# A change to a kernel

A Trainium2 kernel in raw Bass. Each change is traced through the code before it is run; then its result is given, and at the end why.

## The inputs

From the reference program:

~~~python
D_MODEL = 1024
BATCH = 1
SEQ = 256
DEPTH = 2
CHUNK = 64
D_MIX = D_MODEL
GM_WIDTH = D_MIX // 2
GM_HEADS = 8
GM_HEAD_DIM = GM_WIDTH // GM_HEADS
GM_BLOCK = 128
SB_WIDTH = D_MIX - GM_WIDTH
SB_HEADS = 8
SB_HEAD_DIM = SB_WIDTH // SB_HEADS
SB_BLOCK = 128
IN_COLS = 2 * GM_WIDTH + 3 * SB_WIDTH
PEER_HEADS = 8
PEER_QUERY_DIM = 256
PEER_HALF = PEER_QUERY_DIM // 2
N_KEYS = 128
N_EXPERTS = N_KEYS * N_KEYS
PEER_TOPK = 16
PEER_BLOCK = 128
ADA_SCALE = 0.5
EPS = 1e-6
N_EVEN = (DEPTH + 1) // 2
N_ODD = DEPTH // 2
D_FF = 2816
FFN_RES = 0.5
NORM_EPS = 1e-6
POOL_WINDOWS = (2, 4, 8, 16)
N_POOL_GROUPS = 4
POOL_WIDTH = D_MODEL // 2
POOL_GROUP = POOL_WIDTH // N_POOL_GROUPS
CONV_WIDTH = D_MODEL // 2
CONV_KERNEL = 31
AB_IN = POOL_WIDTH + 2 * CONV_WIDTH
AB_OUT = POOL_WIDTH + CONV_WIDTH
N_HEADS = 16
HEAD_DIM = 64
ATTN_WIDTH = N_HEADS * HEAD_DIM
N_IDX_HEADS = 8
IDX_DIM = 64
TOPK_MAX = 256
Q_BLOCK = 128
C_IN = sum(C_SPLITS)
REL_BUCKETS = 32
REL_MAX_DIST = 128
def setup_inputs(seed=0):
    out = dict(first_inputs(seed))
    for name, value in second_inputs(seed + 1).items():
        if name != "x":
            out[name + "_2"] = value
    for name, value in third_inputs(seed + 2).items():
        if name != "x":
            out[name + "_3"] = value
    return out
def setup_inputs(seed=0):
    import zlib
    import numpy as np
    out = dict(_drawn_inputs(seed))
    spreads = {}
    factors = {'d_skip_3': 2.758}
    for name, (base, spread) in spreads.items():
        noise = np.random.default_rng([zlib.crc32(name.encode()), seed]).standard_normal(out[name].shape)
        drawn = base * np.exp(spread * noise) if base else spread * noise
        out[name] = __import__('jax').numpy.asarray(drawn.astype(out[name].dtype))
    for name, factor in factors.items():
        out[name] = (out[name] * factor).astype(out[name].dtype)
    return out
~~~

## The kernel

This version passes the check below. Parts that the changes do not touch are left out, as marked.

~~~python
from collections import namedtuple
from contextlib import ExitStack, contextmanager
import math
import numpy as np
import concourse.bass as bass
from concourse import mybir
ALU = mybir.AluOpType
ACT = mybir.ActivationFunctionType
AX = mybir.AxisListType
F32 = mybir.dt.float32
F32R = mybir.dt.float32r
I32 = mybir.dt.int32
# ... lines 13 to 30 left out
TOPK = 16
# ... lines 32 to 35 left out
PAIR = 2
URING = 10
VRING = 10
NDIAG = 12
VLAG = 8
TAIL = 40
# ... lines 42 to 49 left out
def shape_constants():
    i = np.arange(P)
    eye = np.eye(P)
    before = i[:, None] < i[None, :]
    upto = i[:, None] <= i[None, :]
    strict3 = np.concatenate([before, np.ones((P, P)), before], 1)
    count = np.minimum(np.arange(SEQ)[None] + 1, np.array([2, 4, 8, 16])[:, None])
# ... lines 57 to 64 left out
    parts = {
# ... lines 66 to 76 left out
        "invcount": np.tile((1.0 / count[:, :16]).reshape(1, -1), (P, 1)),
# ... lines 78 to 93 left out
class Program:
# ... lines 95 to 115 left out
        self.after = table("after")
# ... lines 117 to 146 left out
    def col(self, name, j=0):
        for g, rows in enumerate(PARAM_GROUPS):
            at = 0
            for n, count in rows:
                if n == name:
                    return self.prm[:, g, at + j:at + count]
                at += count
        raise KeyError(name)
    def plan(self):
# ... lines 156 to 182 left out
        for l in range(2):
            stages += [(f"mix_in{l}", lin(a["w_in"][l], full(2560))),
                       (f"mix_out{l}", lin(a["w_out"][l], full(D))),
                       (f"peer_q{l}", lin(a["peer_wq"][l], full(2048)))]
# ... lines 187 to 247 left out
    def sum_side(self, ve, count):
        for n in range(self.side_taken, self.side_taken + count):
# ... lines 250 to 258 left out
        self.side_taken += count
# ... lines 260 to 269 left out
    def place_side(self, ctx, count):
        self.side_ring = self.sb("ada_ring", [P, SIDE_RING, SIDE_COLS], ctx=ctx)
        self.side_acc = self.sb("ada_sums", [P, 6, D], ctx=ctx)
        self.side_end += count
# ... lines 274 to 279 left out
    def stage(self, names, weights=None, side=None):
# ... lines 281 to 286 left out
        with nc.Block(no_gpsimd_drain=True) as block:
# ... lines 288 to 290 left out
            if weights or side is not None:
                @block.sync
                def _(sp):
                    self.load_weights(sp, weights, side)
            yield block, namedtuple("StageSemaphores", names)(*mine[:len(names)])
    def norm_vector(self, ve, S, scale, shift, between=None):
# ... lines 297 to 311 left out
    def norm_tensor(self, pe, S, src=None):
# ... lines 313 to 343 left out
    def project(self, pe, S, jobs, actT, kts, first=0):
# ... lines 345 to 371 left out
    def load_constants(self):
        nc, a = self.nc, self.a
        with ExitStack() as ctx, self.stage("rows turned turned_out") as (block, S):
# ... lines 375 to 378 left out
            for g, group in enumerate(PARAM_GROUPS):
                at = 0
                for name, count in group:
                    src = a[name]
                    flat = src.rearrange(" ".join("abc"[:len(src.shape)]) + " -> (" + " ".join("abc"[:len(src.shape)]) + ")")
                    dmas.append((rows[at:at + count, g, :], flat.rearrange("(r p) -> r p", p=P)))
                    at += count
# ... lines 386 to 427 left out
    def ffn(self, name, gain=None, layer_norm=None):
        nc = self.nc
        with ExitStack() as ctx, self.stage(
# ... lines 431 to 448 left out
            def count(n, i, per):
# ... lines 450 to 457 left out
            def up(pe, c, i, parity, half, head=False):
                pe.wait_ge(S.w_lo, count(c + 1, i, 3 * WINDOWS))
# ... lines 460 to 468 left out
            def turn(pe, s, i, parity):
                pe.wait_ge(S.hid_ready, count(s + 1, i, WINDOWS))
# ... lines 471 to 475 left out
            def down(pe, s, c, i, first=False):
                pe.wait_ge(S.w_lo, count(c + 1, i, 3 * WINDOWS))
                pe.wait_ge(S.hid_lo, count(s + 1, i, WINDOWS))
# ... lines 479 to 516 left out
            def _(act):
                def hi(c, i=None):
                    act.wait_ge(self.w_landed[(base + c) % RING], landed(c, i))
                    if c >= SPLIT:
                        act.wait_ge(self.w_used, count(base + c - SPLIT + 1, i, 3 * WINDOWS))
                    nc.scalar.copy(halves(c)[0], self.ring[:, (base + c) % RING, :]).then_inc(S.w_hi, 1)
                def silu_step(s, i, used):
                    act.wait_ge(self.w_used, count(base + used, i, 3 * WINDOWS))
# ... lines 525 to 533 left out
                def hid_hi(s, i):
                    act.wait_ge(S.hid_turned, count(s + 1, i, WINDOWS))
# ... lines 536 to 573 left out
            def _(ve):
                def lo(c, i=None):
                    ve.wait_ge(S.w_hi, count(c + 1, i, 3 * WINDOWS))
                    slot = self.ring[:, (base + c) % RING, :]
                    nc.vector.tensor_tensor(halves(c)[1], slot, halves(c)[0], ALU.subtract).then_inc(S.w_lo, 1)
                def window(s, i):
                    ve.wait_ge(S.silu_done, count(s + 1, i, WINDOWS))
# ... lines 581 to 591 left out
                    ve.wait_ge(S.hid_hi, count(s + 1, i, WINDOWS))
# ... lines 593 to 718 left out
    def mixer(self, l):
        nc, a = self.nc, self.a
        with ExitStack() as ctx:
# ... lines 722 to 732 left out
            with self.stage("n_ms n_rstd n_xn n_tr n_hT p_free0 p_free1", f"mix_in{l}", side=2 * group) as (block, S):
# ... lines 734 to 754 left out
                def _(ve):
# ... lines 756 to 761 left out
                    for j, dst, scale in ((2, QT, 0.125), (3, KT_, 1.0)):
                        count = left * 5 // 8 if j == 2 else left // 2
                        self.sum_side(ve, count)
                        left -= count
# ... lines 766 to 773 left out
            with ExitStack() as inner, self.stage("scores sp keep summed expo att pv wT wT_out v_ms v_rstd v_hat gated gated_out gate_sum gate_out ada_sum",
# ... lines 775 to 843 left out
                def _(act):
# ... lines 845 to 852 left out
                    def weights(h):
# ... lines 854 to 860 left out
                    for h in range(HEADS):
                        if h + 2 < HEADS:
                            log_keep(h + 2)
                        weights(h)
# ... lines 865 to 994 left out
    def peer(self, l):
        nc, a = self.nc, self.a
        with ExitStack() as ctx:
# ... lines 998 to 1019 left out
            shifted = self.sb("gate_shifted", [P, PAIR, TOPK], ctx=ctx)
# ... lines 1021 to 1026 left out
            slots = len(item_of)
            def column(n):
                p = item_of[n]
                return TOPK * work[p][1] + n - start[p]
            def columns(p):
                return slice(TOPK * work[p][1], TOPK * (work[p][1] + work[p][2]))
            tail = [n for n in range(slots - TAIL, slots) if n % 3 == 2]
            summed = [n for n in range(slots) if n not in tail]
            def top16(values, indices, src, n):
                for half in range(2):
                    c = slice(8 * half, 8 * half + 8)
                    for i in range(n):
                        nc.vector.max(values[:, i, c], src[:, i, :])
                    nc.vector.drain()
                    yield
                    for i in range(n):
                        nc.vector.max_index(indices[:, i, c], values[:, i, c], src[:, i, :])
                    nc.vector.drain()
                    yield
                    if half == 0:
                        for i in range(n):
                            nc.vector.match_replace(src[:, i, :], values[:, i, c], src[:, i, :], TAKEN)
                        nc.vector.drain()
                        yield
            def lists(p):
                b, h, heads = work[p]
                n = 2 * heads
                yield from top16(v16, i16, SC[:, b, 2 * h:2 * h + n], n)
                nc.vector.tensor_copy(i16f[:, 0:n], i16[:, 0:n])
                v = v16[:, 0:n].rearrange("p (h s) k -> p s h k", s=2)
                full = [P, heads, TOPK, TOPK]
                nc.vector.tensor_tensor(cand[:, 0:heads].rearrange("p h (x y) -> p h x y", x=TOPK),
                                        v[:, 0].unsqueeze(3).to_broadcast(full), v[:, 1].unsqueeze(2).to_broadcast(full), ALU.add)
                nc.vector.drain()
                yield
            def pairs(ve, S, p):
                b, h, heads = work[p]
                full = [P, heads, TOPK, TOPK]
                r = slice(0, heads)
                yield from top16(ts, tp, cand, heads)
                if p > 0:
                    ve.wait_ge(S.expd, p)
                nc.vector.tensor_tensor(shifted[:, r], ts[:, r], ts[:, r, 0:1].to_broadcast([P, heads, TOPK]),
                                        ALU.subtract).then_inc(S.shifted, 1)
                nc.vector.tensor_scalar(part[:, 0, r], tp[:, r], 4, None, ALU.logical_shift_right)
                nc.vector.tensor_scalar(part[:, 1, r], tp[:, r], 15, None, ALU.bitwise_and)
                nc.vector.drain()
                nc.vector.tensor_copy(partf[:, :, r], part[:, :, r])
                nc.vector.drain()
                yield
                idx = i16f[:, 0:2 * heads].rearrange("p (h s) k -> p s h k", s=2)
                for s in range(2):
                    nc.vector.tensor_tensor(pick[:, r], partf[:, s, r].unsqueeze(3).to_broadcast(full),
                                            self.iota16.unsqueeze(1).unsqueeze(1).to_broadcast(full), ALU.is_equal)
                    nc.vector.drain()
                    yield
                    nc.vector.tensor_tensor(pick[:, r], pick[:, r], idx[:, s].unsqueeze(2).to_broadcast(full), ALU.mult)
                    nc.vector.drain()
                    yield
                    nc.vector.tensor_reduce(found[:, s, r], pick[:, r], AX.X, ALU.add)
                    nc.vector.drain()
                    yield
                i = slice(0, TOPK * heads)
                nc.vector.scalar_tensor_tensor(idf[:, i], found[:, 0, r].rearrange("p h k -> p (h k)"), float(P),
                                               found[:, 1, r].rearrange("p h k -> p (h k)"), ALU.mult, ALU.add)
                nc.vector.drain()
                nc.vector.tensor_scalar(E[:, b, columns(p)], idf[:, i], float(l * P * P), None, ALU.add).then_inc(S.ids, 1)
            def gates(ve, S, p):
                b, h, heads = work[p]
                ve.wait_ge(S.expd, p + 1)
                g = G[:, b, columns(p)].rearrange("p (h k) -> p h k", h=heads)
                r = slice(0, heads)
                nc.vector.tensor_reduce(sums[:, r], g, AX.X, ALU.add)
                nc.vector.drain()
                nc.vector.reciprocal(rsum[:, r], sums[:, r])
                nc.vector.drain()
                nc.vector.tensor_tensor(g, g, rsum[:, r].unsqueeze(2).to_broadcast([P, heads, TOPK]), ALU.mult)
                nc.vector.drain()
            def exponentials(act, S, p):
                b, h, heads = work[p]
                act.wait_ge(S.shifted, p + 1)
                nc.scalar.activation(G[:, b, columns(p)], shifted[:, 0:heads].rearrange("p h k -> p (h k)"),
# ... lines 1109 to 1115 stand in the diff
                acc = QT[:, 0].rearrange("p t n -> p (t n)")
                rest = QT[:, 1].rearrange("p t n -> p (t n)")
                spare = self.xn[:].rearrange("p b d -> p (b d)")
                dots, wts = spare[:, 0:P], spare[:, P:2 * P]
                pace = spare[:, 2 * P:4 * P]
                diag = spare[:, 4 * P:].rearrange("p (d n) -> p d n", n=P)
                shift = self.mod[:, 3 * KT:4 * KT]
                parts = HEADS // PAIR
                H = [self.PS[:, 6:8, :].rearrange("p h n -> p (h n)"), self.PS[:, 4:6, :].rearrange("p h n -> p (h n)")]
                used = l * -(-len(summed) // 2)
                def slot_landed(sem, ring, m):
                    return sem[m % ring], 16 * (m // ring + 1)
                def collected(b, h):
                    return b + 1 + (2 * h if h < 2 else 2 * (h // 2) + 2)
                @block.tensor
                def _(pe):
                    def scores(j, first, last):
                        for b in range(NB):
                            for i in range(first, last):
                                ins = nc.tensor.matmul(self.PS[:, 4 + b, i * P:(i + 1) * P],
                                                       QT[:, j % 2, i, b * P:(b + 1) * P], keysT[:, i % 2, :],
                                                       start=True, stop=True)
                            ins.then_inc(S.scores, 1)
                    def back(b):
                        for k in range(KT):
                            ins = nc.tensor.transpose(H[b][:, k * P:(k + 1) * P], self.hT[:, k, b * P:(b + 1) * P], self.ident)
                        ins.then_inc(S.back, 1)
                    self.norm_tensor(pe, S)
                    pe.wait_ge(side, 32)
                    for i in range(2):
                        ins = nc.tensor.transpose(self.PS[:, 3, i * P:(i + 1) * P], keys[:, i, :], self.ident)
                    ins.then_inc(S.keysT, 1)
                    pe.wait_ge(S.n_hT, self.N_HT)
                    wq = [self.take(pe).rearrange("p (k n) -> p k n", k=4) for _ in range(2)]
                    for e in range(2):
                        for k in range(KT):
                            for t in range(2):
                                c = (2 * e + t) * P
                                ins = nc.tensor.matmul(self.PS[:, e, t * SEQ:(t + 1) * SEQ], wq[k // 4][:, k % 4, c:c + P],
                                                       self.hT[:, k, :], start=(k == 0 and t == 0), stop=(k == KT - 1),
                                                       skip_group_check=True)
                        if e == 0:
                            ins.then_inc(S.half, 1)
                            back(0)
                            pe.wait_ge(S.keysT_out, 1)
                        else:
                            ins.then_inc(self.w_used, 2)
                        pe.wait_ge(S.queries, e + 1)
                        scores(0, 2 * e, 2 * e + 2)
                    for j in range(1, parts):
                        self.project(pe, S, [("F", 512)], self.hT, KT, first=j)
                        pe.wait_ge(S.queries, j + 2)
                        pe.wait_ge(S.score_out, 2 * j + 2)
                        scores(j, 0, LISTS)
                    pe.wait_ge(S.score_out, 2 * parts + 2)
                    back(1)
                    pe.wait_ge(S.p_free0, 4)
                    pe.wait_ge(S.p_free1, 4)
                    for r, n in enumerate(summed):
                        b, m = work[item_of[n]][0], l * slots + n
                        if r % 2 == 0:
                            pe.wait_ge(S.diag, r // 2 + 1)
                        pe.wait_ge(*slot_landed(self.v_landed, VRING, m))
                        for h in range(2):
                            ins = nc.tensor.matmul(self.PS[:, 2 * b + h, :], diag[:, r % NDIAG, :],
                                                   rowsV[:, m % VRING, h * BANK:(h + 1) * BANK],
                                                   start=(n % (slots // NB) == 0),
                                                   stop=(n == slots // NB - 1 or n == summed[-1]), skip_group_check=True)
                        if r % 2 == 1 or r == len(summed) - 1:
                            ins.then_inc(self.v_used, 1)
                @block.scalar
                def _(act):
                    for i, name in enumerate(("peer_k1", "peer_k2")):
                        act.dma_start(keys[:, i, :], a[name][l]).then_inc(side, 16)
                    self.norm_scalar(act, S, self.modA[:, 1, :], shift)
                    def queries(j, e):
                        nc.scalar.copy(QT[:, j % 2, 2 * e:2 * e + 2, :].rearrange("p t n -> p (t n)"),
                                       self.bank(j, e)).then_inc(self.freed(S, j), 1)
                    def collect(j, first, last, count):
                        for b in range(NB):
                            act.wait_ge(S.scores, count + b + 1)
# ... lines 1197 to 1199 left out
                    queries(0, 0)
                    nc.scalar.drain().then_inc(S.queries, 1)
                    collect(0, 0, 2, 0)
                    self.leave(act, 0)
                    queries(0, 1)
                    nc.scalar.drain().then_inc(S.queries, 1)
                    collect(0, 2, 4, 2)
                    exponentials(act, S, 0)
                    for j in range(1, parts):
# ... lines 1209 to 1211 left out
                        for e in range(2):
                            queries(j, e)
                        nc.scalar.drain().then_inc(S.queries, 1)
# ... lines 1215 to 1217 left out
                    for p, (b, h, heads) in enumerate(work):
                        c = columns(p)
                        act.wait_ge(S.dots, p + 1)
                        nc.scalar.activation(wts[:, c], dots[:, c], ACT.Gelu_apprx_tanh).then_inc(S.gelu, 1)
                        act.wait_ge(S.weights, p + 1)
                        for n in range(start[p], start[p] + TOPK * heads):
                            if n not in tail:
                                r = summed.index(n)
                                if r >= NDIAG and r % 2 == 0:
                                    act.wait_ge(self.v_used, used + (r + 2 - NDIAG) // 2)
                                ins = nc.scalar.activation(diag[:, r % NDIAG, :], self.ident, ACT.Copy,
                                                           scale=wts[:, column(n):column(n) + 1])
                                if r % 2 == 1 or r == len(summed) - 1:
                                    ins.then_inc(S.diag, 1)
                            if n == start[p] + TOPK - 1 and p + 2 < len(work):
                                exponentials(act, S, p + 2)
                @block.vector
                def _(ve):
                    def weigh(p):
                        c = columns(p)
                        ve.wait_ge(S.gelu, p + 1)
                        nc.vector.tensor_tensor(wts[:, c], wts[:, c], G[:, work[p][0], c], ALU.mult)
                        nc.vector.drain().then_inc(S.weights, 1)
                    def products(p, ahead):
                        b, h, heads = work[p]
                        size = TOPK * heads
                        for i in range(size):
                            n = start[p] + i
                            m, e = l * slots + n, column(n)
                            ve.wait_ge(*slot_landed(self.u_landed, URING, m))
                            ins = nc.vector.tensor_tensor_reduce(rowsU[:, m % URING, :], rowsU[:, m % URING, :], H[b], 1.0, 0.0, ALU.mult,
                                                                 ALU.add, dots[:, e:e + 1])
                            if i % 2 == 1:
                                ins.then_inc(self.u_used, 1)
                            if i == 1 and p > 0:
                                weigh(p - 1)
                            if i == size - 4:
                                gates(ve, S, p)
                            for _ in range(3 - heads):
                                next(ahead, None)
                        nc.vector.drain().then_inc(S.dots, 1)
                    def choose(p):
                        b, h, heads = work[p]
                        ve.wait_ge(S.score_out, collected(b, h + heads - 1))
                        yield from lists(p)
                        yield from pairs(ve, S, p)
                    def residual(b):
                        sums = self.PS[:, 2 * b:2 * b + 2, :]
                        pair = acc.rearrange("p (h n) -> p h n", h=2)
                        ve.wait_ge(self.v_used, used + -(-sum(n < (b + 1) * slots // NB for n in summed) // 2))
                        if b == 1:
                            nc.vector.tensor_tensor(rest.rearrange("p (h n) -> p h n", h=2), sums,
                                                    rest.rearrange("p (h n) -> p h n", h=2), ALU.add)
                            nc.vector.drain()
                            nc.vector.tensor_tensor(acc, rest, self.gate[:, 1, :], ALU.mult)
                        else:
                            nc.vector.tensor_tensor(pair, sums, self.gate[:, 1, :].rearrange("p (h n) -> p h n", h=2), ALU.mult)
                        nc.vector.drain()
                        nc.vector.tensor_tensor(self.X[:, b, :], self.X[:, b, :], acc, ALU.add)
                        nc.vector.drain()
                    self.norm_vector(ve, S, self.modA[:, 1, :], shift)
                    ve.wait_ge(S.keysT, 1)
                    nc.vector.tensor_copy(keysT[:].rearrange("p i n -> p (i n)"), self.PS[:, 3, 0:2 * P]).then_inc(S.keysT_out, 1)
                    for _ in choose(0):
                        pass
                    for p, (b, h, heads) in enumerate(work):
                        if h == 0:
                            ve.wait_ge(S.back, b + 1)
                        products(p, choose(p + 1) if p + 1 < len(work) else iter(()))
                        if p == 6:
                            residual(0)
                    weigh(len(work) - 1)
                    for i, n in enumerate(tail):
                        m, e = l * slots + n, column(n)
                        ve.wait_ge(*slot_landed(self.v_landed, VRING, m))
                        row = rowsV[:, m % VRING, :]
                        if i == 0:
                            ins = nc.vector.tensor_scalar(rest, row, wts[:, e:e + 1], None, ALU.mult)
                        else:
                            ins = nc.vector.scalar_tensor_tensor(rest, row, wts[:, e:e + 1], rest, ALU.mult, ALU.add)
                        ins.then_inc(S.tail, 1)
                        nc.vector.drain()
                    residual(1)
                @block.gpsimd
                def _(pool):
                    def gather(n, table, rows, ring, landed):
                        m = l * slots + n
# ... lines 1305 to 1311 stand in the diff
                        if m + 2 > URING:
# ... lines 1313 to 1321 stand in the diff
                        if any(i in tail for i in before):
# ... lines 1323 to 1339 stand in the diff
        with ExitStack() as ctx:
            u = self.sb("pool_u", [P, 4, 16 + SEQ], ctx=ctx)
            val = self.sb("conv_value", [P, 4, SEQ], ctx=ctx)
            z = self.sb("conv_z", [P, 4, PAD + SEQ], ctx=ctx)
            YT = self.sb("pool_conv_yT", [P, KT, SEQ], ctx=ctx)
            sig = self.sb("conv_sigmoid", [P, 4, SEQ], ctx=ctx)
            pw = self.sb("pool_w", [P, 4, P], ctx=ctx)
            side = nc.alloc_semaphore("pool_w_landed")
            gain = self.col("mix_norm_2")[:, 0:KT]
            with self.stage("n_ms n_rstd n_xn n_tr n_hT p_free0 p_free1 sig", "ab_in") as (block, S):
                @block.tensor
                def _(pe):
                    self.norm_tensor(pe, S)
                    pe.wait_ge(S.n_hT, self.N_HT)
                    self.project(pe, S, [("F", 512)] * 3, self.hT, KT)
                @block.scalar
                def _(act):
                    act.dma_start(pw[:], a["pool_w_2"][0].rearrange("g c d -> c g d")).then_inc(side, 16)
                    self.norm_scalar(act, S, gain, None)
                    self.leave(act, 2)
                    for e in range(2):
                        nc.scalar.activation(sig[:, 2 * e:2 * e + 2, :].rearrange("p t n -> p (t n)"), self.bank(2, e),
                                             ACT.Sigmoid).then_inc(S.sig, 1)
                @block.vector
                def _(ve):
                    nc.vector.memset(u[:, :, 0:16], 0.0)
                    nc.vector.memset(z[:, :, 0:PAD], 0.0)
                    self.norm_vector(ve, S, gain, None)
                    for j, dst in ((0, u[:, :, 16:]), (1, val[:])):
                        self.leave(ve, j)
                        for e in range(2):
                            nc.vector.tensor_copy(dst[:, 2 * e:2 * e + 2, :],
                                                  self.bank(j, e).rearrange("p (t n) -> p t n", t=2)).then_inc(self.freed(S, j), 1)
                    nc.vector.drain()
                    ve.wait_ge(S.sig, 2)
                    nc.vector.tensor_tensor(z[:, :, PAD:], val[:], sig[:], ALU.mult)
                @block.gpsimd
                def _(pool):
                    self.norm_gpsimd(pool, S)
            with self.stage("diag conv_pe pool_in pool_mm pool_out mean_mm centred var_mm c_var c_rstd c_diag c_spread zn conv_out sq") as (block, S):
                W = 16 + SEQ
                s2 = self.sb("sum2", [P, 4, W], ctx=ctx)
                s4 = self.sb("sum4", [P, 4, W], ctx=ctx)
                diff = self.sb("pool_diff", [P, 4, SEQ], ctx=ctx)
                conv = self.sb("conv_out", [P, 4, SEQ], ctx=ctx)
                NDIAG = 8
                diag = self.sb("tap_diag", [P, NDIAG, P], ctx=ctx)
                row = self.sb("chan_rows", [P, SEQ], ctx=ctx)
                sq = sig
                taps = self.col("conv_w_2").rearrange("p (j c) -> p j c", c=4)
                bias = self.col("conv_b_2")
                @block.scalar
                def _(act):
                    n = 0
                    for c in (2, 3):
                        for j in range(KERN):
                            if n >= NDIAG:
                                act.wait_ge(S.conv_pe, n - NDIAG + 1)
                            nc.scalar.activation(diag[:, n % NDIAG, :], self.ident, ACT.Copy, scale=taps[:, j, c:c + 1]).then_inc(S.diag, 1)
                            n += 1
                        act.wait_ge(S.conv_pe, n)
                        nc.scalar.activation(conv[:, c, :], self.PS[:, c - 2, 0:SEQ], ACT.Identity, bias=bias[:, c:c + 1]).then_inc(S.conv_out, 1)
                    g, b = self.col("conv_ln_g_2"), self.col("conv_ln_b_2")
                    act.wait_ge(S.zn, 1)
                    for c in range(4):
                        nc.scalar.activation(YT[:, 4 + c, :], conv[:, c, :], ACT.Silu, bias=b[:, c:c + 1], scale=g[:, c:c + 1])
                @block.tensor
                def _(pe):
                    n = 0
                    for c in (2, 3):
                        for j in range(KERN):
                            pe.wait_ge(S.diag, n + 1)
                            nc.tensor.matmul(self.PS[:, c - 2, 0:SEQ], diag[:, n % NDIAG, :], z[:, c, j:j + SEQ],
                                             start=(j == 0), stop=(j == KERN - 1)).then_inc(S.conv_pe, 1)
                            n += 1
                        if c == 2:
                            pe.wait_ge(side, 16)
                            pe.wait_ge(S.pool_in, 1)
                            for g in range(4):
                                ins = nc.tensor.matmul(self.PS[:, 2 + g // 2, (g % 2) * SEQ:(g % 2 + 1) * SEQ], pw[:, g, :], diff[:, g, :],
# ... lines 1420 to 1432 left out
                    for b in range(NB):
                        ins = nc.tensor.matmul(self.PS[:, 6, b * P:(b + 1) * P], self.ones, diag[:, b, :], start=True, stop=True)
                    ins.then_inc(S.c_spread, 1)
                @block.vector
                def _(ve):
# ... lines 1438 to 1476 left out
                    for b in range(NB):
                        ins = nc.vector.tensor_scalar(diag[:, b, :], self.ident, self.rstd[:, b:b + 1], None, ALU.mult)
# ... lines 1479 to 1748 left out
    def mamba(self, ctx, YS, QT):
        nc, a = self.nc, self.a
        XS = self.sb("ssm_x", [P, NB, SSM_D], ctx=ctx)
        with ExitStack() as scan:
# ... lines 1753 to 1866 left out
            with ExitStack() as inner, self.stage(
# ... lines 1868 to 1957 left out
                def _(ve):
# ... lines 1959 to 1961 left out
                    def weights(n):
# ... lines 1963 to 1981 left out
                    weights(0)
                    for n in range(len(work)):
                        if n + 1 < len(work):
                            weights(n + 1)
# ... lines 1986 to 2194 left out
~~~

## The check

Each version is built for the chip and then run in the instruction-level simulator with its race detector on. The run must end, and the outputs must be finite and agree with the reference within bounds. A version can fail by a data race, a semaphore race, a deadlock, NaN or inf, wrong values, a read of memory that it has not written, or a refusal by the build. The simulator fills memory that was never written with NaN and refuses most reads of bytes that still belong to an earlier tile.

## Change 1, to the kernel above

~~~diff
--- before.py
+++ after.py
@@ -1109,7 +1109,7 @@
                                      ACT.Exp).then_inc(S.expd, 1)
             with self.stage(
                     "n_ms n_rstd n_xn n_tr n_hT p_free0 p_free1 back keysT keysT_out half scores score_out "
-                    "queries shifted expd ids dots gelu weights diag tail", f"peer_q{l}") as (block, S):
+                    "queries shifted expd ids dots gelu weights diag tail paced", f"peer_q{l}") as (block, S):
                 QT = self.sb("peer_qT", [P, 2, LISTS, SEQ], ctx=ctx)
                 rowsU = self.sb("u_rows", [P, URING, D], ctx=ctx)
                 rowsV = self.sb("v_rows", [P, VRING, D], ctx=ctx)
@@ -1305,7 +1305,7 @@
                         pool.indirect_dma_start(rows[:, m % ring, :], None, a[table].rearrange("l n d -> (l n) d"),
                                                 bass.IndirectOffsetOnAxis(ap=E[:, work[item_of[n]][0], column(n):column(n) + 1], axis=0)
                                                 ).then_inc(landed[m % ring], 16)
-                    def gather_u(n):
+                    def gather_u(n, v):
                         m = l * slots + n
                         if n == start[item_of[n]]:
                             pool.wait_ge(S.ids, item_of[n] + 1)
@@ -1313,9 +1313,12 @@
                             pool.wait_ge(self.u_used, (m + 2 - URING) // 2)
                         for i in range(2):
                             gather(n + i, "peer_u", rowsU, URING, self.u_landed)
-                        nc.gpsimd.memset(pace, 0.0)
-                        nc.gpsimd.drain()
-                    def gather_v(n):
+                        pause(n // 2 + v // 2)
+                    def pause(count):
+                        if count > 0:
+                            pool.wait_ge(S.paced, count)
+                        nc.gpsimd.memset(pace, 0.0).then_inc(S.paced, 1)
+                    def gather_v(n, u):
                         before = [i for i in (n - VRING, n + 1 - VRING) if i >= 0]
                         if any(i in summed for i in before):
                             pool.wait_ge(self.v_used, used + summed.index(max(i for i in before if i in summed)) // 2 + 1)
@@ -1323,17 +1326,16 @@
                             pool.wait_ge(S.tail, 1 + tail.index(max(i for i in before if i in tail)))
                         for i in range(2):
                             gather(n + i, "peer_v", rowsV, VRING, self.v_landed)
-                        nc.gpsimd.memset(pace, 0.0)
-                        nc.gpsimd.drain()
+                        pause(u // 2 + n // 2)
                     self.norm_gpsimd(pool, S)
                     v = 0
                     for n in range(0, slots, 2):
-                        gather_u(n)
+                        gather_u(n, v)
                         if n + 2 >= start[item_of[v]] + TOPK * work[item_of[v]][2] + VLAG:
-                            gather_v(v)
+                            gather_v(v, n + 2)
                             v += 2
                     for v in range(v, slots, 2):
-                        gather_v(v)
+                        gather_v(v, slots)
     def pool_conv(self):
         nc, a = self.nc, self.a
         PAD = KERN - 1
~~~

### Trace

1. The diff, hunk by hunk.
 - Hunk 1 adds the stage semaphore `paced` as the 23rd name of the peer stage.
 - Hunk 2 gives `gather_u` a second argument `v`.
 - Hunk 3 replaces `memset(pace)` plus `drain()` in `gather_u` by `pause(n // 2 + v // 2)`. It defines `pause`, which waits on `S.paced`, sets `pace` to zero and increments `S.paced`. `gather_v` gains `u`.
 - Hunk 4 replaces the same pair in `gather_v` by `pause(u // 2 + n // 2)` and passes the counts at three call sites.
 - The memory touched is `pace`, columns 256 to 511 of `self.xn` seen flat. Rings, PSUM and gather indices are unaltered.

2. Do the counts equal the pauses already issued?
 - Each call of either gather function issues one pause. `for n in range(0, slots, 2)` calls `gather_u` at each trip, so n // 2 u-pauses precede it, and `v += 2` follows each v call, so v // 2 v-pauses precede it.
 - First trip: n=0, v=0, so count is 0. `if count > 0` skips the wait, and the memset takes `paced` to 1.
 - Second trip: n=2, v=0, so count is 1, which the first memset supplies. Value becomes 2.
 - First v call, with u = n+2: at n=22, v=0, there were 12 u-pauses, numbered for n=0 to 22. The wait is 24 // 2 + 0 = 12, exact.
 - Next u call: n=24, v=2 gives 12 + 1 = 13, exact.
 - Tail loop: `gather_v(v, slots)` gives slots // 2 + v // 2. All u calls are done, v // 2 v calls are done, and the next trip is one higher. Exact to the end.

3. Is the name `v` read before it is set? `v = 0` stands before the loop, and `gather_u(n, v)` passes it as an argument. The tail loop `for v in range(v, slots, 2)` evaluates its start once. Both are sound Python. `gather_v(n, u)` uses `n` as the v index, which is how the call passes it.

4. Can a wait hang? Every wait in `pause` is for a memset issued earlier on the same queue, and a memset needs nothing that comes after it. `pool.wait_ge(S.paced, count)` therefore always returns. The waits on `S.ids`, `u_used`, `v_used` and `S.tail` are the same expressions in the same order as before.

5. Is the increment unambiguous? Only GpSimd memsets raise `S.paced`, each by 1, and each wait asks for all that have been issued. With at most one outstanding when the next is tested, no other increment can satisfy a wait early. The Bass rule that compute increments may be 1 fits, and the DMA increments use other semaphores.

6. Are two memsets of `pace` ordered against each other? The drain that ordered them is gone. The second memset is preceded by a wait on the first one's completion increment. The Trainium skill, on the GPSIMD engine page, states that completion gates whatever waits on the instruction's semaphore and includes data landed in SBUF. `.then_inc(S.paced, 1)` sits on the memset itself, so the write-after-write is closed by that wait.

7. Did the removed drains order anything else?
 - What stood after a drain was the next gather: its waits, then `indirect_dma_start` reading `E` and writing a ring slot.
 - `E` is written by VectorE under `.then_inc(S.ids, 1)`, waited for at `n == start[item_of[n]]`; a v gather follows its item's u gathers by at least VLAG.
 - Slot reuse for u waits on `self.u_used` at (m + 2 - 10) // 2. For m = 10 this is 1, raised by the second reduce over slots 0 and 1.
 - Slot reuse for v waits on `v_used` or `S.tail`. A GpSimd memset over `pace` shares no bytes with these. The drain carried only pacing here.

8. Can gathers now run further ahead and break a ring or a completion semaphore? The next pair may be issued while the memset runs, but each slot has its own semaphore `landed[m % ring]` and a slot is not reissued before its reader has finished. At most ten gathers per ring are outstanding, the bound that the waits already set.

9. Does `pace` collide with other users of `self.xn`?
 - `dots` and `wts` take columns 0 to 255, and `diag` starts at 512. `pace` is 256 to 511, disjoint from each.
 - Earlier in the stage the normalised rows lie in `xn` and are read by `norm_tensor`. The first memset comes after `S.ids` reaches 1, which needs scores, which need `S.n_hT`; those reads are over.

10. What follows the last memset of the stage?
 - The last `gather_v(slots - 2, slots)` pauses at a count of slots - 1, and its memset raises `paced` to slots. No wait asks for that value, and no drain now follows. Previously one did.
 - The stage is opened with `nc.Block(no_gpsimd_drain=True)`. The next stage that normalises writes `self.xn`, and the semaphore may be handed out again or cleared.
 - Whether this is ordered depends on the barrier at block exit and on the reuse of `mine`. If the barrier has GpSimd signal only from its sequencer, the skill's PSUM page warns that such a signal does not mean completion, and then the memset and its increment are unordered with what follows.
 - If the barrier waits for engine completion, the place is closed. Lines 281 to 286 and 288 to 290 are left out, and the printed lines do not decide it. In time the memset ends well before the stage does, because the tail still has to consume the last gathered rows.

11. Does a 23rd name fit? `mine[:len(names)]` needs at least 23 entries. How `mine` is made is left out; were it a fixed list of 22, the build would refuse the stage. Nothing printed says so.

12. Is the new operand legal? `memset` on an fp32 SBUF slice by GpSimd is unchanged, and a compute increment on it is ordinary. No memory grows.

13. Weighing. Inside the stage all waits match their counts exactly, and the write order on `pace` is closed by the semaphore. The riskiest place is the final, unwaited memset of `pace` in a block that names `no_gpsimd_drain`; a race on `xn` or on the reused semaphore would be the first failure there, with the semaphore list a smaller risk. No printed line makes either certain, while the inner access is closed by `pool.wait_ge(S.paced, count)`. The forecast leans to a pass, with a sizeable doubt left at the stage's end.

Verdict before the run: it passes the check (chance of passing: 56 in 100).

### Result

The version failed with a semaphore race.

~~~text
SemaphoreRace: Pool (I-6380) clears semaphore 146:stage1_22 from 256 to 0 but is not ordered after these increments of it, which may then land after it:
  Pool (I-6357) (incremented it to 256)
~~~

## Trying a fix

Step 10 found it: with `slots` 256, the last `gather_v` waits for 255 and its memset, Pool I-6357, raises `S.paced` to 256. No wait or drain follows, so Pool's clear I-6380 of semaphore 146, `stage1_22`, is unordered after it.

~~~diff
--- before.py
+++ after.py
@@ -1337,4 +1337,5 @@
                     for v in range(v, slots, 2):
                         gather_v(v, slots)
+                    pool.wait_ge(S.paced, slots)
     def pool_conv(self):
         nc, a = self.nc, self.a
~~~

The two gather functions issue 128 pauses each, so a wait for `slots`, 256, is reached exactly and counts the last increment. It stands on Pool before the stage ends, so Pool's clear comes after it, and so does any later write over `pace`. The last memset needs nothing beyond the wait, so no deadlock is added. What remains is a fault that the first message hid, for which no printed line gives grounds. Chance of passing: 94 in 100.

The patched version passed the check.

The run confirms that a wait for 256 after the last pause closes the race and that the count is reachable; the patched version was not run on a chip. It cures the fault and keeps the whole change, giving up only the overlap of the last memset with Pool's leaving the stage. The forecast's "so does any later write over `pace`" rests on block-exit lines left out. The printed code shows no second place to mend.

## Why change 1 failed

The rule comes from the message: a clear must be ordered after every earlier increment of the semaphore. A wait for one count less than the last covers all increments but that one. The Trainium skill's PSUM page supplies the reason: the sequencer waits for earlier instructions to be dispatched, not completed. In the passing kernel the memsets raised no semaphore, and a drain followed each.

On a chip, a late increment could leave the semaphore at 1 after the clear. Whether timing permits that is not settled by the printed lines; not run.

The trace in hindsight. Step 10 reached the place, then let an unseen barrier decide and leaned on time: "the memset ends well before the stage does". Time orders nothing. The printed `no_gpsimd_drain=True`, the removed drains and the missing wait for `slots` gave the stronger reading, and step 13 should have made it the forecast.

Step 5 asked only whether an increment could satisfy a wait early; it did not test the last increment against a clear. Step 7's "The drain carried only pacing here" is false: the last drain also completed the last memset before Pool left the stage. Step 7's lag of "at least VLAG" does not hold for the last item either: `n + 2` never passes `slots`, so its v gathers come from the closing loop, and only Pool's program order puts them after its u gathers and the wait on `S.ids`.

The worry in step 11 is refuted, since the build ran with `stage1_22`. Step 10's possible race on `self.xn` was not reported; in the patched version the added wait completes the last memset before Pool goes on.

To carry over. When per-instruction drains are replaced by a counting semaphore, check that a wait, a drain or another completion order puts the last increment before the clear of the stage's semaphores, above all in a block that skips the engine's drain at its end.
